# A change to a kernel

A Trainium2 kernel in raw Bass. Each change is traced through the code before it is run; then its result is given, and at the end why.

## The inputs

From the reference program:

~~~python
D_MODEL = 2048
BATCH = 1
SEQ = 256
DEPTH = 1
DEC_BATCH = 8
DEC_SEQ = 8
PAST_LEN = 2048
PAGE_SIZE = 128
E_A = D_MODEL // 2
HA = 4
DA = E_A // HA
CHUNK = 128
HB = 4
E_B = D_MODEL // 2
DV = E_B // HB
DK = DV // 2
K_B = HB * DK
GATE_RANK = 16
GATE_TAU = 16.0
GLA_CHUNK = 16
PLE_DIM = 256
EPS = 1e-6
SPLIT_SIZES = (E_A, E_A, E_A, K_B, K_B, E_B, E_B, GATE_RANK, D_MODEL, D_MODEL)
N_IN = sum(SPLIT_SIZES)
kernel_name = "hybrid_gmlp_gla_gated_merge_step"
_drawn_inputs = setup_inputs
def setup_inputs(seed: int = 0) -> dict:
    key = jax.random.key(seed)
    ks = jax.random.split(key, 20)
    f32 = jnp.float32
    nrm = lambda k, shape, scale: jax.random.normal(k, shape, f32) * scale
    return {
        "x_prompt": nrm(ks[0], (BATCH, SEQ, D_MODEL), 1.0),
        "x_sample": nrm(ks[1], (DEC_BATCH, DEC_SEQ, D_MODEL), 1.0),
        "p_prompt": nrm(ks[2], (DEPTH, BATCH, SEQ, PLE_DIM), 1.0),
        "p_sample": nrm(ks[3], (DEPTH, DEC_BATCH, DEC_SEQ, PLE_DIM), 1.0),
        "state_gla": nrm(ks[4], (DEPTH, DEC_BATCH, HB, DK, DV), 0.5),
        "g_pre": 1.0 + nrm(ks[5], (DEPTH, D_MODEL), 0.05),
        "w_in": nrm(ks[6], (DEPTH, D_MODEL, N_IN), D_MODEL ** -0.5),
        "g_v": 1.0 + nrm(ks[7], (DEPTH, E_A), 0.05),
        "w_s": nrm(ks[8], (DEPTH, HA, CHUNK, CHUNK), CHUNK ** -0.5),
        "b_s": 1.0 + nrm(ks[9], (DEPTH, HA, CHUNK), 0.1),
        "w_a2": nrm(ks[10], (DEPTH, GATE_RANK, K_B), GATE_RANK ** -0.5),
        "b_a": nrm(ks[11], (DEPTH, K_B), 0.1),
        "g_o": 1.0 + nrm(ks[12], (DEPTH, HB, DV), 0.05),
        "w_pa": nrm(ks[13], (DEPTH, E_A, D_MODEL), E_A ** -0.5),
        "w_pb": nrm(ks[14], (DEPTH, E_B, D_MODEL), E_B ** -0.5),
        "w_o": nrm(ks[15], (DEPTH, D_MODEL, D_MODEL), D_MODEL ** -0.5),
        "g_post": 1.0 + nrm(ks[16], (DEPTH, D_MODEL), 0.05),
        "w_pg": nrm(ks[17], (DEPTH, D_MODEL, D_MODEL), D_MODEL ** -0.5),
        "w_pe": nrm(ks[18], (DEPTH, PLE_DIM, D_MODEL), PLE_DIM ** -0.5),
    }
def setup_inputs(seed=0):
    import zlib
    import numpy as np
    out = dict(_drawn_inputs(seed))
    spreads = {}
    factors = {}
    for name, (base, spread) in spreads.items():
        noise = np.random.default_rng([zlib.crc32(name.encode()), seed]).standard_normal(out[name].shape)
        drawn = base * np.exp(spread * noise) if base else spread * noise
        out[name] = __import__('jax').numpy.asarray(drawn.astype(out[name].dtype))
    for name, factor in factors.items():
        out[name] = (out[name] * factor).astype(out[name].dtype)
    return out
~~~

## The kernel

This version passes the check below. Parts that the changes do not touch are left out, as marked.

~~~python
from contextlib import ExitStack, contextmanager
import concourse.bass as bass
import numpy as np
from concourse import mybir
F32, F32R, I32 = mybir.dt.float32, mybir.dt.float32r, mybir.dt.int32
ACT = mybir.ActivationFunctionType
ALU = mybir.AluOpType
P = 128
D = 2048
SEQ, CHUNK = 256, 128
DEC_B, DEC_L = 8, 8
DEC = DEC_B * DEC_L
T = SEQ + DEC
EA = EB = D // 2
HA, HB = 4, 4
WAVE = 4
DV, DK = EB // HB, EB // HB // 2
RANK, TAU, EPS = 16, 16.0, 1e-6
PLE = 256
KX = D // P
KE = EA // P
UK = 8
BLK = 32
NBLK = SEQ // BLK
MID = BLK // 2 - 1
GRP = BLK // DEC_L
S_K = 0
S_Q = S_K + HB
S_V = S_Q + HB
S_ZB = S_V + KE
S_VA = S_ZB + KE
S_ZA = S_VA + KE
S_U = S_ZA + KE
S_GATE = S_U + KE
S_WO = S_GATE + 3 * KX
S_PE = S_WO + KX
S_PG = S_PE + 2
STEPS = S_PG + KX
UNITS = 2 * STEPS
C_GPRE, C_GV, C_GO, C_BA, C_GPOST, C_PARAMS = 0, KX, KX + KE, KX + 2 * KE, KX + 2 * KE + HB, 2 * KX + 2 * KE + HB
C_ID, C_ONE, C_ATT, C_ATS, C_RESET = 0, P, 2 * P, 3 * P, 3 * P + DEC
C_LOWER = C_RESET + T
C_CONSTS = C_LOWER + 1
class Tally:
    def __init__(self, sem, value=0):
        self.sem, self.base, self.k = sem, value, 0
    @property
    def value(self):
        return self.base + self.k
    def up(self, ins):
        ins.then_inc(self.sem, 1)
        self.k += 1
    def next(self, eng, n=1):
        self.k += n
        eng.wait_ge(self.sem, self.value)
@contextmanager
def repeat(eng, n, per):
    starts = {t: t.value for t in per}
    with eng.Fori(0, n) as i:
        for t, by in per.items():
            t.base, t.k = starts[t] + by * i, 0
        yield i
        for t, by in per.items():
            assert t.k == by, (t.sem, t.k, by)
    for t, by in per.items():
        t.base, t.k = starts[t] + by * n, 0
def build(nc, A, O):
    ctx = ExitStack()
    with ctx:
        XC = 8
        XB = KX // XC
        def sem(name):
            return ctx.enter_context(nc.semaphore(name))
        KB = 1024
        start = -(-nc.sbuf_base // 64) * 64
        SMALL = 19 * KB + 256 + 512 + 32
        total = 188 * KB + SMALL
        ctx.enter_context(nc.sbuf_tensor("arena", [P, (total + start - nc.sbuf_base + 3) // 4 + 1], F32))
        def at(name, off, shape, dtype=F32):
            assert off + int(np.prod(shape[1:])) * 4 <= total, name
            return nc.alloc_sbuf_tensor_at(name, shape, dtype, offset=start + off)
        W0, XG0, M0, Y0, X0, C0 = 0, 48 * KB, 88 * KB, 128 * KB, 168 * KB, 188 * KB
        TB = T * 4
# ... lines 84 to 119 left out
        q_x = at("q_among_zeros", M0 + 7 * slot, [P, HB, DEC_B, BLK])
        oq = at("o_old_states", M0 + 5 * slot + 2 * TB, [P, DEC_B // GRP, DV])
        za_gate = at("za_gate", M0, [P, KE, T])
        va_t = at("va_tokens", Y0 + 28 * KB, [P, 2, EA])
# ... lines 124 to 132 left out
        mlo = at("m_lo", M0 + 20 * KB, [P, KX, T], F32R)
        vx_t = at("v_stacked_rows", Y0, [P, DEC_B, DV], F32R)
        kx_t = at("k_stacked_rows", Y0 + 8 * KB, [P, DEC_B, DK], F32R)
        v_ts = at("v_tokens_dec", Y0 + 12 * KB, [DEC, EB])
        att_s = at("att_dec", Y0 + 16 * KB, [DEC, HB, DEC])
# ... lines 138 to 144 left out
        AK_PARTS = ((0, 0, HB, ak_hi_0), (1, 0, HB // 2, ak_hi_1[0]), (1, HB // 2, HB, ak_hi_1[1]))
        ak_lo = at("att_and_kd_lo", Y0 + 28 * KB, [P, 2, HB, SEQ + DK], F32R)
        wr_raw = at("w_alr_raw", Y0 + 23 * KB, [P, KX, BLK])
        wr = at("w_alr_scaled", Y0 + 25 * KB, [P, KX, BLK])
        places = [at(f"state_dec{n}", o, [P, HB, DV]) for n, o in
                  enumerate((M0 + 4 * slot, M0, M0 + 4 * KB, Y0 + 17 * KB, Y0 + 24 * KB, M0 + 6 * slot))]
        s0 = [places[n] for n in (0, 1, 2, 4, 3, 5, 0, 4)]
# ... lines 152 to 175 left out
        def col(c, i):
            return par[:, c + i:c + i + 1]
        def new_tokens(x):
            return x[:, :, SEQ:T].rearrange("p h (b t) -> p b h t", t=DEC_L)
        bank = [ctx.enter_context(nc.psum_tensor(f"bank{b}", [P, 512], F32)) for b in range(8)]
        VT_STEPS = {S_V + 5: (0, 4), S_V + 7: (4, 2), S_ZB: (6, 2), S_ZB + 2: (8, 8), S_ZB + 5: (16, 8), S_ZB + 6: (24, 8)}
        KT_STEPS = {S_ZB + 3: (0, 8), S_ZB + 4: (8, 8)}
        OP_BANKS = (0, 2, 3, 4, 5, 6, 7, 1)
        PE_BANKS = ((4, 5, 6, 7), (0, 1, 2, 3), (4, 5, 6, 7), (0, 1, 2, 3))
        VAT_STEPS = (0, 0, 0, 0, 4, 4, 4, 4, 0, 3, 5, 5, 3)
        O_NORM = S_ZA + 5
        D64, D128, DDEC = NBLK, NBLK + 4, NBLK + 5
        PG_BANKS = (4, 5, 6, 7)
        SP_BANKS = (2, 3, 5, 6, 7, 4, 2, 3)
        Q_BANKS = (6, 7, 0, 1)
        NORM_BANK = 3
# ... lines 192 to 230 left out
        oq_done, oq_copied = sem("o_old_states_done"), sem("o_old_states_copied")
        kv_done, st_ready = sem("kv_done"), sem("st_ready")
        o_done, o_copied = sem("o_done"), sem("o_copied")
        ws_masked = sem("ws_masked")
# ... lines 235 to 254 left out
        r_rows = nc.dram_tensor("r_rows", (HB, T), F32, kind="Internal").ap()
        v_rows = nc.dram_tensor("v_rows", (DEC_B, 2, 2, DEC_L, EB), F32, kind="Internal").ap()
        k_rows = nc.dram_tensor("k_rows", (DEC_B, 2, 2, DEC_L, HB * DK), F32, kind="Internal").ap()
        block = ctx.enter_context(nc.Block())
        @block.sync
        def _(sp):
            def load_x(c):
                sp.dma_start(x_sb[:, XB * c:XB * c + XB, :], A["x_t"][:, XB * c:XB * c + XB, :])\
                  .then_inc(x_loaded[c], 16)
            def load_unit(u):
                sp.dma_start(raw[:, u % 4], A["w_units"][u]).then_inc(raw_loaded[u % 4], 16)
# ... lines 266 to 268 left out
            for k in (2, 3):
                half = slice(WAVE * (k % 2), WAVE * (k % 2) + WAVE)
                sp.dma_start(x_sb[:, k:k + 1, :], A["x_t"][:, k:k + 1, :]).then_inc(x_third if k == 2 else x_loaded[1], 16)
                sp.dma_start(raw[:, 1, half], A["w_units"][1][:, half]).then_inc(w_third if k == 2 else raw_loaded[1], 16)
# ... lines 273 to 284 left out
            def store_part(part, twin):
                sp.dma_start(v_rows[:, twin, part], v_parts[:, part, :].bitcast(F32)).then_inc(rows_stored, 16)
                sp.dma_start(k_rows[:, part, twin], k_parts[:, part, :].bitcast(F32)).then_inc(rows_stored, 16)
            def load_rows(h):
                rows = slice(BLK * h, BLK * h + BLK)
                sp.dma_start(vx_t[rows, :, :].bitcast(F32), v_rows[:, :, :, :, DV * h:DV * h + DV]
                             .rearrange("b m n t v -> (m n t) b v")).then_inc(rows_loaded, 16)
                sp.dma_start(kx_t[rows, :, :].bitcast(F32), k_rows[:, :, :, :, DK * h:DK * h + DK]
                             .rearrange("b m n t v -> (m n t) b v")).then_inc(rows_loaded, 16)
            turn = (S_ZB + 6) // 2
# ... lines 295 to 316 left out
        def _(act):
            sig_t, m_full_t, out_t = Tally(sig_done), Tally(m_full), Tally(out_ready)
            def copy_o_and_state(i):
                act.wait_ge(op_done, i + 1)
                act.activation(o_sb[:, i, 0:SEQ], bank[OP_BANKS[i]][:, 0:SEQ], ACT.Copy).then_inc(op_copied, 1)
                act.activation(st[:, i, :], bank[OP_BANKS[i]][:, SEQ:SEQ + DK], ACT.Copy).then_inc(op_copied, 1)
            def split_hi(s, i=None, halves=(0, 1)):
                for half in halves:
                    q = 2 * (s % 2) + half
                    turn = 16 * ((s + 2) // 2 + 1)
                    used = 2 * (s + 2) + half - 3
                    act.wait_ge(raw_loaded[q], turn if i is None else 16 * i + turn)
                    act.wait_ge(units_used, used if i is None else 4 * i + used)
                    act.activation(whi[:, q], raw[:, q], ACT.Copy).then_inc(hi_ready, 1)
# ... lines 331 to 357 left out
            def root(n, out, x):
                act.wait_ge(var_ready, n)
                act.activation(out, x, ACT.Sqrt).then_inc(r_ready, 1)
# ... lines 361 to 382 left out
            def sigmoid(s):
                act.wait_ge(acc_read, s + 1)
                sig_t.up(act.activation(sig[:, s % 2, :], tmp[:, s % 2, :], ACT.Sigmoid))
            def load_s0(b):
                act.dma_start(s0[b][:], A["s0"][b].rearrange("h d v -> d h v")).then_inc(s0_loaded[b], 16)
            def finish(b):
                act.wait_ge(st_ready, HB * (b + 1))
                act.dma_start(O["st_dec"][b].rearrange("h d v -> d h v"), s0[b][:]).then_inc(s0_stored[b], 16)
            def round_v(n):
                act.wait_ge(vt_ready, 16 * (n + 1))
                act.activation(v_hi[:, 4 * n:4 * n + 4],
                               v_t[:, :, 512 * n:512 * n + 512].rearrange("p c (i f) -> p i c f", f=P), ACT.Copy)\
                   .then_inc(vp_hi, 1)
            def round_att_and_kd(lo, hi):
                for c, h0, h1, x in AK_PARTS:
                    act.activation(x[:, :, max(lo - P * c, 0):hi - P * c], ak[:, c, h0:h1, max(lo, P * c):hi], ACT.Copy)\
                       .then_inc(ak_rounded, 1)
# ... lines 400 to 467 left out
            for b, s in enumerate(range(S_ZA, S_U)):
                if b == 0:
                    act.wait_ge(oq_done, DEC_B)
                    for g in range(2):
                        act.activation(oq[:, g, :], bank[2 + g][:, 0:DV], ACT.Copy).then_inc(oq_copied, 1)
                split_hi(s)
                if b == 0:
# ... lines 475 to 548 left out
            def round_h(k):
                act.wait_ge(h_full, k + 1)
                act.activation(mhi[:, k, :], h_sb[:, k, :], ACT.Copy).then_inc(h_rounded, 1)
# ... lines 552 to 572 left out
            def last_gate(s, b, i=None, used=None, at_=None):
                used = used or 2 * s + 2
                if s >= S_PG + 2:
                    n = S_PE + s - S_PG - 1
                    act.wait_ge(acc_read, n if i is None else 2 * i + n)
                act.wait_ge(units_used, used if i is None else 4 * i + used)
                sig_t.up(act.activation(sig[:, b, :], bank[at_ or b][:, 0:T], ACT.Sigmoid))
            def store(j):
                out_t.next(act)
                act.dma_start(O["y"][:, j, :], pe_out[:, j, :]).then_inc(out_stored, 16)
# ... lines 583 to 600 left out
        def _(dve):
# ... lines 602 to 605 left out
            out_t = Tally(out_ready)
            st_t = Tally(st_ready)
            def then(ins):
                own.up(ins)
                dve.wait_ge(dve_own, own.value)
            def low(q, ready, used):
                dve.wait_ge(hi_ready, ready)
                dve.wait_ge(units_used, used)
                dve.tensor_tensor(wlo[:, q], raw[:, q], whi[:, q].bitcast(F32), ALU.subtract).then_inc(lo_ready, 1)
            def split_lo(s, i=None):
                for half in range(2):
                    u = 2 * (s + 2) + half
                    low(2 * (s % 2) + half, *((u + 1, u - 3) if i is None else (4 * i + (u + 1), 4 * i + (u - 3))))
            def sums(s, i=None, by=4):
                dve.wait_ge(units_used, 2 * s + 2 if i is None else by * i + (2 * s + 2))
            def variance(out, src, n):
                then(dve.tensor_scalar(out, src, 1.0 / n, EPS, ALU.mult, ALU.add))
                dve.reciprocal(out, out).then_inc(var_ready, 1)
            dve.wait_ge(par_loaded, 16)
            def add_squares(c):
                dve.wait_ge(squared, c + 1)
                then(dve.tensor_tensor(squares[:, 0:2, :], squares[:, 0:2, :], squares[:, 2 * c:2 * c + 2, :], ALU.add))
# ... lines 628 to 660 left out
            def add_in_parts(parts, total, x, y):
                own.up(dve.tensor_tensor(parts[:, 0, :], x, y, ALU.add))
                then(dve.tensor_tensor(total, x, y, ALU.add))
                return dve.tensor_tensor(parts[:, 1, :], total, parts[:, 0, :].bitcast(F32), ALU.subtract)
# ... lines 665 to 668 left out
            def spans():
                prompt = [x[:, :, 0:SEQ].rearrange("p h (c t) -> p h c t", t=BLK) for x in (cum, q_mid, k_dec)]
                dec = [x[:, :, SEQ:T].rearrange("p h (c t) -> p h c t", t=DEC_L) for x in (cum, k_dec)]
                mid = prompt[0][:, :, :, MID:MID + 1].to_broadcast([P, HB, NBLK, BLK])
                end = prompt[0][:, :, :, BLK - 1:BLK].to_broadcast([P, HB, NBLK, BLK])
                end_d = dec[0][:, :, :, DEC_L - 1:DEC_L].to_broadcast([P, HB, DEC_B, DEC_L])
                dve.tensor_tensor(prompt[1], prompt[0], mid, ALU.subtract).then_inc(spans_ready, 1)
                dve.tensor_copy(q_mid[:, :, SEQ:T], cum[:, :, SEQ:T]).then_inc(spans_ready, 1)
                dve.tensor_tensor(prompt[2], end, prompt[0], ALU.subtract).then_inc(spans_ready, 1)
                dve.tensor_tensor(dec[1], end_d, dec[0], ALU.subtract).then_inc(spans_ready, 1)
# ... lines 679 to 716 left out
            def keep_decays():
                dve.wait_ge(exps_ready, 1)
                then(dve.tensor_copy(decays[:, :, 0:NBLK], ends))
                then(dve.tensor_tensor(decays[:, :, D64:D64 + 4], decays[:, :, 0:NBLK:2], decays[:, :, 1:NBLK:2], ALU.mult))
                own.up(dve.tensor_tensor(decays[:, :, D128:D128 + 1], decays[:, :, D64 + 2:D64 + 3],
                                         decays[:, :, D64 + 3:D64 + 4], ALU.mult))
                then(dve.tensor_copy(decays[:, :, DDEC:DDEC + DEC_B], ends_d))
            blk_k = k_dec[:, :, 0:SEQ].rearrange("p h (c t) -> p h c t", t=BLK)
            blk_q = q_dec[:, :, 0:SEQ].rearrange("p h (c t) -> p h c t", t=BLK)
            def decayed(out, x, d0, d1=None, step=1, positions=BLK):
                if d0 is None:
                    return dve.tensor_copy(out, x)
                n = 1 if d1 is None else len(range(d0, d1, step))
                by = decays[:, :, d0:(d0 + 1 if d1 is None else d1):step]
                if n == 1:
                    return dve.tensor_tensor(out, x, by.to_broadcast([P, HB, positions]), ALU.mult)
                by = by.rearrange("p h (c o) -> p h c o", o=1).to_broadcast([P, HB, n, positions])
                return dve.tensor_tensor(out, x, by, ALU.mult)
            def gla_inputs(t):
                if t == 1:
                    keep_decays()
                    then(dve.tensor_tensor(q_dec[:], q_dec[:], q_sb[:], ALU.mult))
                elif t == 2:
                    dve.wait_ge(exps_ready, 2)
                    dve.tensor_tensor(k_mid[:], k_mid[:], k_sb[:], ALU.mult).then_inc(gla_in, 1)
                    own.up(decayed(q_64[:, :, :, 0:BLK], blk_q[:, :, 2::4, :], None))
                    then(decayed(q_64[:, :, :, BLK:2 * BLK], blk_q[:, :, 3::4, :], 2, NBLK, 4))
                elif t == 3:
                    dve.wait_ge(exps_ready, 4)
                    dve.tensor_tensor(q_mid[:], q_mid[:], q_sb[:], ALU.mult).then_inc(gla_in, 1)
                    own.up(decayed(q_128[:, :, 0:BLK], blk_q[:, :, 4, :], None))
                    own.up(decayed(q_128[:, :, BLK:2 * BLK], blk_q[:, :, 5, :], 4))
                    then(decayed(q_128[:, :, 2 * BLK:P], q_64[:, :, 1, :], D64 + 2, positions=64))
                elif t == 4:
                    then(dve.tensor_tensor(k_dec[:], k_dec[:], k_sb[:], ALU.mult))
                    own.up(decayed(k_64[:, :, :, 0:BLK], blk_k[:, :, 0::4, :], 1, NBLK, 4))
                    then(decayed(k_64[:, :, :, BLK:2 * BLK], blk_k[:, :, 1::4, :], None))
                elif t == 5:
                    own.up(decayed(k_128[:, :, 0:2 * BLK], k_64[:, :, 0, :], D64 + 1, positions=64))
                    own.up(decayed(k_128[:, :, 2 * BLK:3 * BLK], blk_k[:, :, 2, :], 3))
                    own.up(decayed(k_128[:, :, 3 * BLK:P], blk_k[:, :, 3, :], None))
                    dve.wait_ge(dve_own, own.value)
                    decayed(k_256[:, :, 0:P], k_128[:], D128, positions=P).then_inc(gla_in, 1)
                elif t == 6:
                    decayed(k_256[:, :, P:P + 64], k_64[:, :, 1, :], D64 + 3, positions=64).then_inc(gla_in, 1)
                    decayed(k_256[:, :, P + 64:P + 96], blk_k[:, :, 6, :], 7).then_inc(gla_in, 1)
                    dve.tensor_copy(k_256[:, :, P + 96:SEQ], blk_k[:, :, 7, :]).then_inc(gla_in, 1)
            def k_dec_to_tokens(n):
                ct, pf = n // 4, n % 4
                rows, to = slice(BLK * ct, BLK * ct + BLK), slice(BLK * pf, BLK * pf + BLK)
                dve.transpose(k_ts[rows, :].rearrange("p (h f) -> p h f", f=DK)[:, :, to],
                              k_dec[to, :, SEQ + BLK * ct:SEQ + BLK * ct + BLK]).then_inc(kts_ready, 1)
            def v_dec_to_tokens(n):
                ct, pf = n // 4, n % 4
                rows, to = slice(BLK * ct, BLK * ct + BLK), slice(BLK * pf, BLK * pf + BLK)
                dve.transpose(v_ts[rows, :].rearrange("p (i f) -> p i f", f=P)[:, :, to],
                              v_sb[to, :, SEQ + BLK * ct:SEQ + BLK * ct + BLK]).then_inc(vts_ready, 1)
            def v_to_tokens(n):
                tiles, ct, pf = slice(4 * (n // 16), 4 * (n // 16) + 4), n // 4 % 4, n % 4
                rows, to = slice(BLK * ct, BLK * ct + BLK), slice(BLK * pf, BLK * pf + BLK)
                dve.transpose(v_t[rows, :, :].rearrange("p c (i f) -> p i c f", f=P)[:, tiles, :, to],
                              v_sb[to, tiles, 0:SEQ].rearrange("p i (c q t) -> p i c q t", c=2, t=BLK)[:, :, :, ct, :])\
                   .then_inc(vt_ready, 1)
            def some_v_to_tokens(s):
                if s in VT_STEPS:
                    first, n = VT_STEPS[s]
                    dve.wait_ge(acc_read, S_V + 4 if first + n <= 16 else S_V + KE)
                    for m in range(first, first + n):
                        v_to_tokens(m)
            for t, s in enumerate(range(S_V, S_ZB)):
                split_lo(s)
                sums(s)
                acc_t.up(dve.tensor_tensor(v_sb[:, t, :], bank[s % 2][:, 0:T], r, ALU.mult))
                if t == 0:
                    spans()
                else:
                    gla_inputs(t - 1)
                if t >= 6:
                    dve.wait_ge(dve_own, own.value)
                    for n in range(4 * (t - 6), 4 * (t - 6) + 4):
                        k_dec_to_tokens(n)
                some_v_to_tokens(s)
            def gate_input(s, n):
                sums(s)
                if n >= 2:
                    dve.wait_ge(gate_ready, n - 1)
                acc_t.up(dve.tensor_tensor(tmp[:, s % 2, :], bank[s % 2][:, 0:T], r, ALU.mult))
            def k_to_tokens(n):
                ct, pf = n // 4, n % 4
                rows, to = slice(BLK * ct, BLK * ct + BLK), slice(BLK * pf, BLK * pf + BLK)
                dve.transpose(ak[rows, :, :, SEQ:SEQ + DK].rearrange("p c h f -> p h c f")[:, :, :, to],
                              k_256[to, :, :].rearrange("p h (c q t) -> p h c q t", c=2, t=BLK)[:, :, :, ct, :])\
                   .then_inc(kdt_ready, 1)
            for t, s in enumerate(range(S_ZB, S_VA)):
                split_lo(s)
                gate_input(s, t)
                if t == 0:
                    dve.wait_ge(att_zeroed, 3)
                    dve.wait_ge(att_done, 1)
                    for c in range(2):
                        for g in range(4):
                            b0, b1 = BLK * g, BLK * g + BLK
                            mask = con[b0:b1, C_ATT + b0:C_ATT + b1].bitcast(I32).unsqueeze(1).to_broadcast([BLK, HB, BLK])
                            last = dve.copy_predicated(ak[b0:b1, c, :, P * c + b0:P * c + b1], mask,
                                                       bank[4][b0:b1, P * c:P * c + P]
                                                       .rearrange("p (h t) -> p h t", h=HB))
                        last.then_inc(att_masked, 1)
                    for h in range(HB):
                        r0 = DEC * (h % 2)
                        last = dve.copy_predicated(att_s[:, h, :], con[r0:r0 + DEC, C_ATS:C_ATS + DEC].bitcast(I32),
                                                   bank[3][r0:r0 + DEC, DEC * (h // 2):DEC * (h // 2) + DEC])
                    last.then_inc(att_masked, 1)
                if t == 1:
                    dve.wait_ge(acc_read, S_V + KE)
                    for n in range(2 * (P // BLK)):
                        v_dec_to_tokens(n)
                some_v_to_tokens(s)
                if s in KT_STEPS:
                    first, n = KT_STEPS[s]
                    dve.wait_ge(gla_in, 6)
                    for m in range(first, first + n):
                        k_to_tokens(m)
            def new_state(b):
                dve.wait_ge(kv_done, b + 1)
                dve.wait_ge(oq_done, b + 1)
                for h in range(HB):
                    kv = bank[4 + h][:, DV * (b % 2):DV * (b % 2) + DV]
                    st_t.up(dve.scalar_tensor_tensor(s0[b][:, h, :], s0[b][:, h, :],
                                                     decays[:, h, DDEC + b:DDEC + b + 1], kv, ALU.mult, ALU.add))
            def va_to_tokens(n):
                tiles = slice(4 * (n // 16), 4 * (n // 16) + 4)
                pf, ct = n // 4 % 4, n % 4
                rows, to = slice(BLK * pf, BLK * pf + BLK), slice(BLK * ct, BLK * ct + BLK)
                x = va_sb[rows, tiles, 0:SEQ].rearrange("p i (c t) -> p i c t", t=BLK)[:, :, ct::4, :]
                dst = va_t[to, :, :].rearrange("p c (i f) -> p i c f", f=P)
                dve.transpose(dst[:, tiles, :, rows], x).then_inc(vat_ready, 1)
            def some_to_tokens(step):
                if VAT_STEPS[step]:
                    dve.wait_ge(acc_read, S_VA + (4 if step < KE else KE))
                for n in range(sum(VAT_STEPS[:step]), sum(VAT_STEPS[:step + 1])):
                    va_to_tokens(n)
            for c, s in enumerate(range(S_VA, S_ZA)):
                if c >= 2:
                    new_state(c - 2)
                some_to_tokens(c)
                split_lo(s)
                sums(s)
                acc_t.up(dve.tensor_tensor(va_sb[:, c, :], bank[s % 2][:, 0:T], r, ALU.mult))
            cv_s = cv[:].rearrange("p i (b s) -> p i b s", s=DEC_L)
            sum_s = sp_sb[:, :, SEQ:T].rearrange("p i (b t) -> p i b t", t=DEC_L)
            part_s = sp_part[:].rearrange("p i (b t) -> p i b t", t=DEC_L)
            def spatial_dec(positions):
                for n in positions:
                    x = cv_s[:, :, :, n:n + 1].to_broadcast([P, KE, DEC_B, DEC_L - n])
                    w = wb[:, n, :, n:].unsqueeze(2).to_broadcast([P, KE, DEC_B, DEC_L - n])
                    if n == 0:
                        then(dve.tensor_tensor(sum_s, x, w, ALU.mult))
                    else:
                        then(dve.tensor_tensor(part_s[:, :, :, n:], x, w, ALU.mult))
                        then(dve.tensor_tensor(sum_s[:, :, :, n:], sum_s[:, :, :, n:], part_s[:, :, :, n:], ALU.add))
            for b, s in enumerate(range(S_ZA, S_U)):
                if b < 2:
                    new_state(DEC_B - 2 + b)
                if b < 5:
                    some_to_tokens(KE + b)
                split_lo(s)
                if b == 0:
                    dve.wait_ge(sum_done, 2)
                    variance(tmp[:, 2, 0:DEC + 2], bank[2][:, 0:DEC + 2], EA)
                gate_input(s, KE + b)
                if s == O_NORM:
                    dve.wait_ge(sum_done, 3)
                    variance(r_heads[:, :], bank[4][:, 0:T], DV)
                if b == 1:
                    dve.wait_ge(r_ready, 2)
                    then(dve.tensor_tensor(cv[:], va_sb[:, :, SEQ:T], tmp[:, 2, 0:DEC].unsqueeze(1).to_broadcast([P, KE, DEC]),
                                           ALU.mult))
                    dve.tensor_tensor(cv[:], cv[:], par[:, C_GV:C_GV + KE].unsqueeze(2).to_broadcast([P, KE, DEC]), ALU.mult)\
                       .then_inc(va_normed, 1)
                if b >= 4:
                    dve.wait_ge(sp_done, b // 2 - 1)
                    for c in range(2):
                        i = 2 * (b - 4) + c
                        h = i // 2
                        dve.scalar_tensor_tensor(sp_sb[:, i, 0:SEQ].rearrange("p (c t) -> p c t", t=CHUNK),
                                                 bank[SP_BANKS[i]][:, 0:SEQ].rearrange("p (c t) -> p c t", t=CHUNK), col(C_GV, i),
                                                 bs[:, h:h + 1, :].to_broadcast([P, 2, CHUNK]), ALU.mult, ALU.add)\
                           .then_inc(sp_read, 1)
                if b == 4:
                    dve.wait_ge(va_normed, 1)
                    dve.wait_ge(wb_loaded, 16)
                    spatial_dec(range(0, 3))
                if b == 5:
                    spatial_dec(range(3, 5))
                if b == 6:
                    spatial_dec(range(5, DEC_L))
                    dve.tensor_tensor(sum_s, sum_s, wb[:, DEC_L].unsqueeze(2).to_broadcast([P, KE, DEC_B, DEC_L]), ALU.add)\
                       .then_inc(sp_dec_ready, 1)
            def y_low(j):
                dve.wait_ge(y_rounded, 2 * j + 1)
                dve.tensor_tensor(ylo[0][:, j, :], tmp[:, 2 + j % 2, :], yhi[0][:, j, :].bitcast(F32), ALU.subtract)\
                   .then_inc(y_split, 1)
                dve.wait_ge(y_rounded, 2 * j + 2)
                dve.scalar_tensor_tensor(ylo[1][:, j, :], o_sb[:, j, :], col(C_GO, j), yhi[1][:, j, :].bitcast(F32),
                                         ALU.mult, ALU.subtract).then_inc(y_split, 1)
            dve.wait_ge(gate_ready, 2 * KE)
            dve.wait_ge(samples_gated, 1)
            for j, s in enumerate(range(S_U, S_GATE)):
                split_lo(s)
                sums(s)
                if j >= 2:
                    dve.wait_ge(y_full, j - 1)
                acc_t.up(dve.tensor_tensor(tmp[:, j % 2, :], bank[s % 2][:, 0:T], r, ALU.mult))
                dve.wait_ge(branch_gated, j + 1)
                if j >= 2:
                    dve.wait_ge(y_split, 2 * j - 2)
                dve.wait_ge(acc_read, acc_t.value)
                dve.tensor_tensor(tmp[:, 2 + j % 2, :], tmp[:, j % 2, :], za_gate[:, j, :], ALU.mult).then_inc(y_full, 1)
                if j:
                    y_low(j - 1)
            y_low(KE - 1)
            dve.wait_ge(y_full, KE)
            dve.wait_ge(y_split, 2 * KE)
            with repeat(dve, KX // 2, {acc_t: 6, sig_t: 4, own: 2, m_full_t: 2, m_round_t: 2}) as i:
                for b in range(2):
                    for g in range(3):
                        n = 3 * b + g
                        for half in range(2):
                            u = 2 * (S_GATE + n + 2) + half
                            low(2 * (n % 2) + half, 12 * i + (u + 1), 12 * i + (u - 3))
                        sums(S_GATE + n, i, 12)
                        if g < 2:
                            acc_t.up(dve.tensor_tensor(tmp[:, g, :], bank[n % 2][:, 0:T], r, ALU.mult))
                    sig_t.next(dve, 2)
                    own.up(dve.tensor_tensor(tmp[:, 2, :], bank[2][:, 0:T], sig[:, 0, :], ALU.mult))
                    acc_t.up(dve.tensor_tensor(tmp[:, 3, :], bank[3][:, 0:T], sig[:, 1, :], ALU.mult))
                    dve.wait_ge(acc_read, acc_t.value)
                    m_full_t.up(dve.tensor_tensor(tmp[:, 2, :], tmp[:, 2, :], tmp[:, 3, :], ALU.add))
                    m_round_t.next(dve)
                    dve.tensor_tensor(mlo[:, 2 * i + b, :], tmp[:, 2, :], mhi[:, 2 * i + b, :].bitcast(F32),
                                      ALU.subtract).then_inc(m_split, 1)
# ... lines 958 to 985 left out
            def h_norm(k):
                dve.scalar_tensor_tensor(mo_sb[:, k, :], mo_sb[:, k, :], col(C_GPOST, k), r, ALU.mult, ALU.mult)\
                   .then_inc(hn_ready, 1)
            def h_add(k):
                if k % 4 == 0:
                    dve.wait_ge(xr_loaded[k // 4], 16)
                dve.wait_ge(hn_ready, k + 1)
                dve.tensor_tensor(h_sb[:, k, :], h_sb[:, k, :], mo_sb[:, k, :], ALU.add).then_inc(h_full, 1)
            def h_low(k):
                dve.wait_ge(h_rounded, k + 1)
                dve.tensor_tensor(mlo[:, k, :], h_sb[:, k, :], mhi[:, k, :].bitcast(F32), ALU.subtract)\
                   .then_inc(h_split, 1)
# ... lines 998 to 1015 left out
            def output(j, b, pe_j=None):
                sig_t.next(dve)
                acc_t.up(dve.tensor_tensor(tmp[:, b, :], sig[:, b, :], pe_out[:, j, :] if pe_j is None else pe_j, ALU.mult))
                dve.wait_ge(acc_read, acc_t.value)
                out_t.up(dve.tensor_tensor(pe_out[:, j, :], tmp[:, b, :], h_sb[:, j, :], ALU.add))
                dve.wait_ge(out_ready, out_t.value)
# ... lines 1022 to 1035 left out
            def then(ins):
                own.up(ins)
                pool.wait_ge(pool_own, own.value)
# ... lines 1039 to 1053 left out
            def gate(n, out):
                pool.wait_ge(sig_done, n + 1)
                pool.tensor_tensor(out, tmp[:, n % 2, :], sig[:, n % 2, :], ALU.mult).then_inc(gate_ready, 1)
            def split_v(first, n):
                pool.wait_ge(vp_hi, first // 4 + 1)
                x = v_t[:, :, P * first:P * (first + n)].rearrange("p c (i f) -> p c i f", f=P)
                lo = v_lo[:, :, P * first:P * (first + n)].rearrange("p c (i f) -> p c i f", f=P)
                hi = v_hi[:, first:first + n].rearrange("p i c f -> p c i f")
                pool.tensor_tensor(lo, x, hi.bitcast(F32), ALU.subtract).then_inc(vp_lo, 1)
            def split_att_and_kd(n, lo, hi):
                for m, (c, h0, h1, x) in enumerate(AK_PARTS):
                    pool.wait_ge(ak_rounded, n + m + 1)
                    a, b = max(lo, P * c), hi
                    pool.tensor_tensor(ak_lo[:, c, h0:h1, a:b], ak[:, c, h0:h1, a:b],
                                       x[:, :, a - P * c:b - P * c].bitcast(F32), ALU.subtract).then_inc(ak_split, 1)
# ... lines 1069 to 1127 left out
        def _(pe):
            def product(acc, q, hi, lo, k0, first, last, used=True, wait_k=None):
                for k in range(UK):
                    if wait_k is not None:
                        pe.wait_ge(wait_k, k0 + k + 1)
                    h, l = whi[:, q, k, :], wlo[:, q, k, :]
                    pe.matmul(acc, h, hi[:, k0 + k, :], start=first and k == 0, stop=False)
                    pe.matmul(acc, h, lo[:, k0 + k, :], start=False, stop=False)
                    m = pe.matmul(acc, l, hi[:, k0 + k, :], start=False, stop=last and k == UK - 1)
                m.then_inc(units_used, 1)
            def ready(u, i=None, by=4):
                pe.wait_ge(lo_ready, u + 1 if i is None else by * i + (u + 1))
            def step(s, hi, lo, i=None, by=2, free=None, wait_k=None, acc=None):
                if free is not False:
                    n = s - 1 if free is None else free
                    pe.wait_ge(acc_read, n if i is None else by * i + n)
                acc = acc or bank[s % 2]
                for half in range(2):
                    ready(2 * s + half, i, 2 * by)
                    product(acc[:, 0:T], 2 * (s % 2) + half, hi, lo, UK * half, half == 0, half == 1,
                            wait_k=wait_k)
            def sum_parts(acc, parts):
                pe.matmul(acc, ones_r[:], parts[:, 0, :], start=True, stop=False)
                return pe.matmul(acc, ones_r[:], parts[:, 1, :], start=False, stop=True)
            def sum_partitions(acc, x):
                return pe.matmul(acc, ones, x, start=True, stop=True)
            def three(acc, h, l, hi, lo, first, last):
                pe.matmul(acc, h, hi, start=first, stop=False)
                pe.matmul(acc, h, lo, start=False, stop=False)
                return pe.matmul(acc, l, hi, start=False, stop=last)
            pe.wait_ge(att_zeroed, 1)
            for n in range(5):
                pe.matmul(bank[7][:, 0:2 * P].rearrange("p (h t) -> p h t", h=2), ak[:, 1, 0, P:SEQ], ak[:, 1, 0:2, P:SEQ],
                          start=True, stop=True)
            def rank_parts():
                groups = P // BLK
                for k0 in range(0, KX, groups):
                    for g in range(groups):
                        m = pe.matmul(bank[4][BLK * g:BLK * (g + 1), 0:T], wr[:, k0 + g, :], x_sb[:, k0 + g, :],
                                      start=k0 == 0, stop=k0 == KX - groups)
                return m
            for c in range(XC):
                for k in (2 * c, 2 * c + 1):
                    blocks = range(WAVE * (k % 2), WAVE * (k % 2) + WAVE)
                    if k == 0:
                        pe.wait_ge(x_first_rounded, 1)
                    else:
                        pe.wait_ge(x_rounded, k)
                    if k in (0, 2):
                        pe.wait_ge(hi_half, c + 1)
                    else:
                        pe.wait_ge(hi_ready, c + 1)
                    for n, w in enumerate(blocks):
                        pe.matmul(bank[n][:, 0:T], whi[:, c % 4, w, :], xhi[:, k, :], start=k == 0, stop=False)
                    pe.wait_ge(x_split, k + 1)
                    for n, w in enumerate(blocks):
                        pe.matmul(bank[n][:, 0:T], whi[:, c % 4, w, :], xlo[:, k, :], start=False, stop=False)
                    if k in (0, 2):
                        pe.wait_ge(lo_half, c + 1)
                    else:
                        pe.wait_ge(lo_ready, c + 1)
                    for n, w in enumerate(blocks):
                        m = pe.matmul(bank[n][:, 0:T], wlo[:, c % 4, w, :], xhi[:, k, :], start=False, stop=k == KX - 1)
                m.then_inc(units_used, 1)
            pe.wait_ge(alrw_ready, 1)
            rank_parts().then_inc(alr_done, 1)
            pe.wait_ge(consts_loaded, 16 * 4)
            pe.wait_ge(sq_ready, 1)
            pe.wait_ge(ones_set, 1)
            sum_parts(bank[5][:, 0:T], sq_parts).then_inc(sum_done, 1)
            for s in range(S_Q, S_V):
                n = s - S_Q
                if n < 2:
                    step(s, xhi, xlo, acc=bank[Q_BANKS[n]], free=False)
                else:
                    step(s, xhi, xlo, acc=bank[Q_BANKS[n]], free=S_Q)
                if n == 1:
                    pe.wait_ge(alr_ready, 1)
                    pe.wait_ge(wa_split, 1)
                    pe.wait_ge(acc_read, S_Q)
                    for h in range(HB):
                        for w in (wa_hi, wa_lo):
                            m = pe.matmul(bank[2 + h][:, 0:T], w[:, DK * h:DK * h + DK], alr_hl[:, :], start=w is wa_hi,
                                          stop=w is wa_lo)
                    m.then_inc(logits_done, 1)
            with repeat(pe, KE // 2, {}) as i:
                for b in range(2):
                    step(S_V + b, xhi, xlo, i)
            def o_and_state(i):
                h, dv = i // 2, slice(P * i, P * i + P)
                for c in range(2):
                    acc = bank[OP_BANKS[i]][:, P * c:SEQ + DK]
                    x_hi = ak_hi_1[h // 2][:, h % 2, :] if c else ak_hi_0[:, h, :]
                    x_lo = ak_lo[:, c, h, P * c:SEQ + DK]
                    pe.matmul(acc, v_hi[:, i, c, :], x_hi, start=c == 0, stop=False, skip_group_check=True)
                    pe.matmul(acc, v_hi[:, i, c, :], x_lo, start=False, stop=False, skip_group_check=True)
                    m = pe.matmul(acc, v_lo[:, c, dv], x_hi, start=False, stop=c == 1, skip_group_check=True)
                m.then_inc(op_done, 1)
            for t, s in enumerate(range(S_ZB, S_VA)):
                step(s, xhi, xlo)
                if t == 0:
                    pe.wait_ge(gla_in, 6)
                    for h in range(HB):
                        pe.matmul(bank[2][:, P * h:P * h + P], k_128[:, h, :], q_128[:, h, :], start=True, stop=True)
                    for h in range(HB):
                        for c in range(2):
                            pe.matmul(bank[7][64 * c:64 * c + 64, 64 * h:64 * h + 64], k_64[:, h, c, :], q_64[:, h, c, :],
                                      start=True, stop=True)
                    for h in range(HB):
                        r0 = DEC * (h % 2)
                        pe.matmul(bank[3][r0:r0 + DEC, DEC * (h // 2):DEC * (h // 2) + DEC], k_mid[:, h, SEQ:T],
                                  q_mid[:, h, SEQ:T], start=True, stop=True)
                    for h in range(HB):
                        for g in range(4):
                            t0 = P * (g % 2) + 2 * BLK * (g // 2)
                            pe.matmul(bank[6][BLK * g:BLK * g + BLK, BLK * h:BLK * h + BLK], k_dec[:, h, t0:t0 + BLK],
                                      q_dec[:, h, t0 + BLK:t0 + 2 * BLK], start=True, stop=True)
                    for c in range(2):
                        for h in range(HB):
                            for g in range(4):
                                t0, c0 = P * c + BLK * g, P * c + BLK * h
                                m = pe.matmul(bank[4][BLK * g:BLK * g + BLK, c0:c0 + BLK], k_mid[:, h, t0:t0 + BLK],
                                              q_mid[:, h, t0:t0 + BLK], start=True, stop=True)
                    m.then_inc(att_done, 1)
                if t == 7:
                    pe.wait_ge(ak_split, 6)
                    pe.wait_ge(acc_read, S_VA - 1)
                    for i in range(KE):
                        if i in (0, 4, 6):
                            pe.wait_ge(vp_lo, {0: 1, 4: 2, 6: 3}[i])
                        if i == KE - 1:
                            pe.wait_ge(acc_read, S_VA)
                        o_and_state(i)
            def sequences(b0):
                for b in (b0, b0 + 1):
                    for h in range(HB):
                        rows = slice(BLK * h, BLK * h + BLK)
                        m = pe.matmul(bank[4 + h][:, DV * (b % 2):DV * (b % 2) + DV], kx_t[rows, b, :], vx_t[rows, b, :],
                                      start=True, stop=True)
                    m.then_inc(kv_done, 1)
                if b0 == 0:
                    for g in range(2):
                        for h in range(HB):
                            pe.matmul(bank[2 + g][BLK * h:BLK * h + BLK, 0:DV],
                                      att_s[BLK * g:BLK * g + BLK, h, BLK * g:BLK * g + BLK],
                                      v_ts[BLK * g:BLK * g + BLK, DV * h:DV * h + DV], start=True, stop=False,
                                      skip_group_check=True)
                for b in (b0, b0 + 1):
                    pe.wait_ge(s0_loaded[b], 16)
                    for h in range(HB):
                        m = pe.matmul(bank[2 + b // GRP][BLK * h:BLK * h + BLK, 0:DV], q_x[:, h, b, :],
                                      s0[b][:, h, :], start=False, stop=b % GRP == GRP - 1, skip_group_check=True)
                    m.then_inc(oq_done, 1)
            for c, s in enumerate(range(S_VA, S_ZA)):
                if c < 2:
                    pe.wait_ge(op_copied, 2 * KE if c else 2)
                step(s, xhi, xlo)
                if c == 1:
                    pe.wait_ge(rows_loaded, 16 * 2 * HB)
                    pe.wait_ge(vts_ready, 2 * (P // BLK))
                    pe.wait_ge(q_ready, GRP)
                if c % 2:
                    if c > 1:
                        pe.wait_ge(st_ready, HB * (c - 1))
                    sequences(c - 1)
            for b, s in enumerate(range(S_ZA, S_U)):
                step(s, xhi, xlo)
                if b == 0:
                    pe.wait_ge(sq_ready, 2)
                    pe.wait_ge(oq_copied, 2)
                    sum_partitions(bank[2][:, 0:DEC], v_sum[:, SEQ:T])
                    for t in range(2):
                        m = pe.matmul(bank[2][:, DEC + t:DEC + t + 1], v_sum[:, P * t:P * t + P], ones[:, 0:1], start=True,
                                      stop=True)
                    m.then_inc(sum_done, 1)
                    for i in range(2):
                        for g in range(2):
                            m = pe.transpose(bank[3][:, P * (2 * i + g):P * (2 * i + g) + P], oq[:, g, P * i:P * i + P], ident)
                    m.then_inc(o_done, 1)
                if b == 4:
                    pe.wait_ge(o_squared, HB)
                    pe.wait_ge(st_ready, HB * DEC_B)
                    for h in range(HB):
                        m = pe.matmul(bank[4][BLK * h:BLK * h + BLK, 0:T], ones[:, 0:BLK], o_sum[:, h, :], start=True,
                                      stop=True)
                    m.then_inc(sum_done, 1)
                if b in (4, 6):
                    if b == 4:
                        pe.wait_ge(vat_ready, sum(VAT_STEPS))
                        pe.wait_ge(ws_scaled, 2)
                        pe.wait_ge(o_copied, 2)
                    else:
                        pe.wait_ge(sp_read, 2)
                        pe.wait_ge(var_ready, 3)
                    for i in range(2 * (b - 4), 2 * (b - 4) + 4):
                        for t in range(2):
                            m = pe.matmul(bank[SP_BANKS[i]][:, P * t:P * t + P], va_t[:, t, P * i:P * i + P],
                                          (wst if t else ws_0)[:, i // 2, :], start=True, stop=True)
                    m.then_inc(sp_done, 1)
            for j, s in enumerate(range(S_U, S_GATE)):
                step(s, xhi, xlo)
            with repeat(pe, KX // 2, {}) as i:
                for b in range(2):
                    for g in range(2):
                        step(S_GATE + 3 * b + g, xhi, xlo, i, 6)
                    s = S_GATE + 3 * b + 2
                    pe.wait_ge(y_split, 2 * KE)
                    pe.wait_ge(acc_read, 6 * i + (s - 1))
                    for half in range(2):
                        ready(2 * s + half, i, 12)
                        product(bank[2 + half][:, 0:T], 2 * (s % 2) + half, yhi[half], ylo[half], 0, True, True)
            step(S_WO, mhi, mlo, wait_k=m_split)
            step(S_WO + 1, mhi, mlo)
            with repeat(pe, KX // 2 - 1, {}) as i:
                for b in range(2):
                    step(S_WO + 2 + b, mhi, mlo, i)
            pe.wait_ge(p_split, 1)
            for n in range(4):
                if n == 1:
                    pe.wait_ge(acc_read, S_PE)
                ready(2 * S_PE + n)
                for c in range(4 if n < 3 else 3):
                    if n == 0 and c == 3:
                        pe.wait_ge(sum_last, 1)
                        pe.wait_ge(ones_set, 1)
                        sum_parts(bank[NORM_BANK][:, 0:T], last_parts).then_inc(sum_done, 1)
                    if n >= 2:
                        pe.wait_ge(pe_read, 4 * (n - 2) + c + 1)
                    if n == 1 and PE_BANKS[n][c] == NORM_BANK:
                        pe.wait_ge(last_sum_read, 1)
                    for k in range(PLE // P):
                        m = three(bank[PE_BANKS[n][c]][:, 0:T], whi[:, n, 2 * c + k, :], wlo[:, n, 2 * c + k, :],
                                  p_hi[:, k, :], p_lo[:, k, :], k == 0, k == PLE // P - 1)
                m.then_inc(units_used, 1)
            for c in range(KX // 2):
                for k in (2 * c, 2 * c + 1):
                    w = range(WAVE * (k % 2), WAVE * (k % 2) + WAVE)
                    pe.wait_ge(h_rounded, k + 1)
                    pe.wait_ge(hi_ready, 2 * S_PG + c + 1)
                    for n in range(WAVE):
                        if k == 0:
                            pe.wait_ge(pe_read, 9 + n)
                        pe.matmul(bank[PG_BANKS[n]][:, 0:T], whi[:, c % 4, w[n], :], mhi[:, k, :], start=k == 0, stop=False)
                    pe.wait_ge(h_split, k + 1)
                    for n in range(WAVE):
                        pe.matmul(bank[PG_BANKS[n]][:, 0:T], whi[:, c % 4, w[n], :], mlo[:, k, :], start=False, stop=False)
                    pe.wait_ge(lo_ready, 2 * S_PG + c + 1)
                    for n in range(WAVE):
                        m = pe.matmul(bank[PG_BANKS[n]][:, 0:T], wlo[:, c % 4, w[n], :], mhi[:, k, :], start=False,
                                      stop=k == KX - 1)
                m.then_inc(units_used, 1)
            pe.wait_ge(pe_read, 15)
            for b in range(2):
                step(S_PG + WAVE + b, mhi, mlo, free=False)
            with repeat(pe, KX // 2 - 3, {}) as i:
                for b in range(2):
                    step(S_PG + WAVE + 2 + b, mhi, mlo, i, free=S_PE + WAVE + 1 + b)
            pe.wait_ge(last_kept, 2)
            for k in range(PLE // P):
                m = three(bank[2][:, 0:T], last_hi[:, k, :], last_lo[:, k, :], p_hi[:, k, :], p_lo[:, k, :], k == 0,
                          k == PLE // P - 1)
            m.then_inc(last_done, 1)
def columns():
    sizes = (EA, EA, EA, HB * DK, HB * DK, EB, EB, RANK, D, D)
    u, va, za, q, k, vb, zb, lr, ma, mb = np.cumsum((0,) + sizes[:-1]).tolist()
    order = [s + P * i for s, n in ((k, HB), (q, HB), (vb, KE), (zb, KE), (va, KE), (za, KE), (u, KE)) for i in range(n)]
    return order, lr, ma, mb
def constants():
    c = np.zeros((P, C_CONSTS), np.float32)
    c[:, C_ID:C_ID + P] = np.eye(P)
    c[:, C_ONE:C_ONE + P] = 1
    s, t = np.mgrid[0:P, 0:P]
    c[:, C_ATT:C_ATT + P] = (s // BLK == t // BLK) & (t >= s)
    s, t = np.mgrid[0:DEC, 0:DEC]
    c[:, C_ATS:C_ATS + DEC] = np.tile((s // DEC_L == t // DEC_L) & (t >= s), (P // DEC, 1))
    c[:, C_RESET:C_RESET + T] = 1
    c[:, C_RESET:C_RESET + SEQ:BLK] = 0
    c[:, C_RESET + SEQ:C_RESET + T:DEC_L] = 0
    c[:, C_LOWER] = np.where(np.arange(P) % BLK < RANK, 0, -1)
    return c
def kernel(**inputs):
# ... lines 1409 to 1412 left out
    def tokens_last(prompt, sample):
        x = np.concatenate([prompt.reshape(SEQ, -1), sample.reshape(DEC, -1)])
        return np.ascontiguousarray(x.reshape(T, -1, P).transpose(2, 1, 0))
# ... lines 1416 to 1419 left out
    def add(w, c):
        for k in range(0, w.shape[0], UK * P):
            units[at[0]] = w[k:k + UK * P, c:c + P].reshape(UK, P, P).transpose(1, 0, 2)
            at[0] += 1
    def add_wave(w, cols):
        for u in range(KX // 2):
            rows = w[2 * u * P:2 * (u + 1) * P].reshape(2, P, -1)
            for k in range(2):
                for n, c in enumerate(cols):
                    units[at[0], :, WAVE * k + n] = rows[k][:, c:c + P]
            at[0] += 1
    add_wave(w_in, order[:WAVE])
# ... lines 1432 to 1463 left out
    }
    outs = {"y": (P, KX, T), "st_prompt": (KE, P, DK), "st_dec": (DEC_B, HB, DK, DV), "cv": (KE, P, DEC)}
    nc = _bacc.Bacc("TRN2", target_bir_lowering=False, num_devices=1)
    A = {n: nc.dram_tensor(f"in_{n}", v.shape, F32, kind="ExternalInput").ap() for n, v in arrays.items()}
    O = {n: nc.dram_tensor(f"out_{n}", s, F32, kind="ExternalOutput").ap() for n, s in outs.items()}
# ... lines 1469 to 1471 left out
    return (
        y[:SEQ].reshape(1, SEQ, D),
        y[SEQ:].reshape(DEC_B, DEC_L, D),
        got["out_st_prompt"].reshape(HB, DV, DK).transpose(0, 2, 1)[None, None],
        got["out_st_dec"][None],
        got["out_cv"].transpose(2, 0, 1).reshape(1, DEC_B, DEC_L, EA),
    )
~~~

## The check

Each version is built for the chip and then run in the instruction-level simulator with its race detector on. The run must end, and the outputs must be finite and agree with the reference within bounds. A version can fail by a data race, a semaphore race, a deadlock, NaN or inf, wrong values, a read of memory that it has not written, or a refusal by the build. The simulator fills memory that was never written with NaN and refuses most reads of bytes that still belong to an earlier tile.

## Change 1, to the kernel above

~~~diff
--- before.py
+++ after.py
@@ -1259,12 +1259,6 @@
                             pe.wait_ge(acc_read, S_VA)
                         o_and_state(i)
             def sequences(b0):
-                for b in (b0, b0 + 1):
-                    for h in range(HB):
-                        rows = slice(BLK * h, BLK * h + BLK)
-                        m = pe.matmul(bank[4 + h][:, DV * (b % 2):DV * (b % 2) + DV], kx_t[rows, b, :], vx_t[rows, b, :],
-                                      start=True, stop=True)
-                    m.then_inc(kv_done, 1)
                 if b0 == 0:
                     for g in range(2):
                         for h in range(HB):
@@ -1278,6 +1272,14 @@
                         m = pe.matmul(bank[2 + b // GRP][BLK * h:BLK * h + BLK, 0:DV], q_x[:, h, b, :],
                                       s0[b][:, h, :], start=False, stop=b % GRP == GRP - 1, skip_group_check=True)
                     m.then_inc(oq_done, 1)
+                if b0:
+                    pe.wait_ge(st_ready, HB * b0)
+                for b in (b0, b0 + 1):
+                    for h in range(HB):
+                        rows = slice(BLK * h, BLK * h + BLK)
+                        m = pe.matmul(bank[4 + h][:, DV * (b % 2):DV * (b % 2) + DV], kx_t[rows, b, :], vx_t[rows, b, :],
+                                      start=True, stop=True)
+                    m.then_inc(kv_done, 1)
             for c, s in enumerate(range(S_VA, S_ZA)):
                 if c < 2:
                     pe.wait_ge(op_copied, 2 * KE if c else 2)
@@ -1287,8 +1289,6 @@
                     pe.wait_ge(vts_ready, 2 * (P // BLK))
                     pe.wait_ge(q_ready, GRP)
                 if c % 2:
-                    if c > 1:
-                        pe.wait_ge(st_ready, HB * (c - 1))
                     sequences(c - 1)
             for b, s in enumerate(range(S_ZA, S_U)):
                 step(s, xhi, xlo)
~~~

### Trace

1. The hunks, in order.
 - Hunk 1 removes from the top of `sequences(b0)` the kv loop: matmuls into banks 4 to 7, half `DV * (b % 2)`, reading `kx_t` and `vx_t`, incrementing `kv_done`.
 - Hunk 2 puts the same loop after the `oq_done` loop, preceded by `if b0: pe.wait_ge(st_ready, HB * b0)`.
 - Hunk 3 removes `if c > 1: pe.wait_ge(st_ready, HB * (c - 1))` before `sequences(c - 1)`.

2. Values of the moved wait. Calls come at c = 1, 3, 5, 7 with b0 = 0, 2, 4, 6. The old wait at c = 3 was `HB * 2 = 8`; the new one is `HB * b0 = 8`. At c = 5 both are 16, at c = 7 both 24. The value is the same; only the oq matmuls now precede it.

3. Does the consumer deadlock? `new_state(b)` waits `kv_done >= b + 1` and `oq_done >= b + 1`, then increments `st_ready` four times. For b0 = 2, PE waits for `st_ready >= 8`, which needs new_state(0) and new_state(1). Those need `kv_done >= 2` and `oq_done >= 2`, both given by sequences(0). DVE runs `new_state(c - 2)` at c = 2 and c = 3, ahead of `split_lo` and `acc_t.up` of those steps. PE's step at c = 3 needs `lo_ready` for units made by split_lo two steps earlier, and the wait follows that step. No cycle there.

4. Can PE's oq matmuls now need something later? They wait `s0_loaded[b] >= 16`. The slots are `s0 = [places[n] for n in (0, 1, 2, 4, 3, 5, 0, 4)]`, so b = 6 reuses s0[0]'s place and b = 7 reuses s0[3]'s place. Their loads must follow `finish(0)` and `finish(3)`, which need `st_ready >= 4` and `>= 16`. At c = 7, sequences(6) waits on s0_loaded[6] and [7] before waiting on `st_ready >= 24`. new_state(3) runs at DVE c = 5 and depends on sequences(2), already issued. So s0[7]'s load needs no increment made later in sequences(6). The ACT lines that issue the loads are left out; they can depend on `st_ready` up to the values sequences(4) permits, namely 24, which DVE reaches at c = 7 without sequences(6).

5. Bank 4 to 7 halves: who used them before? In sequences(0), kv writes banks 4 to 7 with no st_ready wait, as before; `op_copied >= 2 * KE` at c = 1 covers the earlier o_and_state banks. For b0 = 2, b = 2 overwrites half 0 read by new_state(0), b = 3 half 1 read by new_state(1); `st_ready >= 8` precedes both. The same engine-bank concern holds: all DVE reads of banks 4 to 7 issued so far are done at that wait, and new_state(2) cannot begin before kv_done 3.

6. A finer question: new_state(2) starts reading bank 4 half 0 after `kv_done >= 3` while PE writes b = 3 into half 1 of bank 4. The Trainium skill's PSUM page says a TensorE write and a VectorE read on one bank and quadrant at once raise a collision. Before the change, did anything block this? new_state(2) also waited `oq_done >= 3`, and the first oq_done of a call was issued after both kv matmul groups; matmuls complete in program order by the TensorE page. So oq_done 3 implied that all of b = 2 and b = 3 kv writes were complete.

7. After the change `oq_done` reaches 3 and 4 before either kv group. new_state(2) is then released by `kv_done = 3`, raised on the last matmul of b = 2. The next PE instructions, b = 3, h = 0..3, write `bank[4 + h][:, DV:2*DV]` with no wait between. DVE's h = 0 instruction reads `bank[4][:, 0:DV]`, all four quadrants. DV = 256, so both halves are 1 KiB of the same 2 KiB bank.

8. Does anything else delay DVE? The only waits in new_state are `kv_done` and `oq_done`. For b0 = 0, new_state(0) at c = 2 follows DVE's work of c = 1; `kv_done` 1 can find DVE parked there. PE after kv_done 1 writes bank 4, 5, 6, 7 for b = 1 while DVE reads banks 4 to 7 in the same order. No semaphore orders these, and bytes differ but bank and quadrants are shared.

9. `start=True` on the b = 1 matmul clears written bits of the bank, not data, so half 0 keeps its values. The oq accumulation in banks 2 and 3 is untouched by the move. The s0 overwrite by new_state(b) still waits for `oq_done >= b + 1`, so reads of old s0 are ordered.

10. Forecast: counts agree, no cycle appears, and values would be right. The fault is the lost ordering between the odd sequence's kv write and new_state's read of the even one in the same banks: a PSUM bank conflict that nothing orders, present on each of the four calls. A race detector that counts bank conflicts should report it first.

Verdict before the run: it fails with a data race (chance of passing: 10 in 100).

### Result

The version failed with a data race.

~~~text
PsumBankConflict: PSUM bank conflict (core 0): DVE READ(bank4) and the earlier PE WRITE(bank4) both use PSUM bank 4, partitions 0-31, and nothing orders them: the earlier instruction is PE instruction #1412 and engine DVE is only synchronized with PE instructions through #1411.
Prior Instruction I-4028 :  PE Matmult out=[dt.float32@bank4_set+256:[[512, 128], [1, 256]]] in=[dt.float32r@v_stacked_rows_98_set+256:[[2048, 32], [1, 256]], dt.float32r@k_stacked_rows_99_set+128:[[1024, 32], [1, 128]]] start_tensor_calc=True stop_tensor_calc=True tile_size=(32, 128) tile_position=(0, 0) 
Current Instruction I-1671 : DVE TensorScalarPtr wait:S[o_old_states_done]>=1 out=[dt.float32@state_dec0_113_set:[[1024, 128], [1, 256]]] in=[dt.float32@state_dec0_113_set:[[1024, 128], [1, 256]], dt.float32@decays_136_set+13:[[96, 128], [1, 1]], dt.float32@bank4_set:[[512, 128], [1, 256]]] op0=AluOpType.mult reverse0=False op1=AluOpType.add reverse1=False apply_transpose=False is_tensor_scalar_addr=False is_scalar_tensor_tensor=True is_tensor_tensor_scan=False negate_second_output=False  update:S[st_ready]++1
~~~

## Trying a fix

Step 7 found it: PE #1412 is the `b = 1`, `h = 0` write at bank4+256; I-1671, `new_state(0)`, is synchronized only through #1411. The repair makes `new_state` wait for its pair's second `kv_done`, keeping the moved loop.

~~~diff
--- before.py
+++ after.py
@@ -838,5 +838,5 @@
                         k_to_tokens(m)
             def new_state(b):
-                dve.wait_ge(kv_done, b + 1)
+                dve.wait_ge(kv_done, 2 * (b // 2) + 2)
                 dve.wait_ge(oq_done, b + 1)
                 for h in range(HB):
~~~

The waits become 2, 2, 4, 4, 6, 6, 8, 8, so every read of banks 4 to 7 follows both writes of its pair, and `st_ready` holds back the next pair. No cycle appears: each pair needs only earlier states. The remaining risk is a left-out line that relied on `oq_done` to mean the kv reads of `vx_t` and `kx_t` had ended; that is possible but less likely. Chance of passing: 83 in 100.

The patched version passed the check.

The run confirms that the patched wait orders each pair's kv writes before `new_state` reads, and that the simulator meets no deadlock or hidden second fault; the patched version was not run on a chip. It cures the fault and keeps the moved loop. Given up is only the overlap of an even state's update with the odd kv writes, which was the conflict where both use one bank and quadrant and is allowed where the banks differ. The forecast's doubt about `oq_done` was a guess at left-out lines.

## Why change 1 failed

By the Trainium skill's PSUM page, two engines may not use one bank and quadrant at once, even on disjoint bytes. Before the change, `dve.wait_ge(oq_done, b + 1)` supplied the order, since a call's oq matmuls followed both of its kv groups. On a chip, accesses that overlap in time raise an error, and the read mostly returns wrong data (not run).

The trace in hindsight. The cause was reached. Steps 6 and 7 decided it by asking what had ordered the odd kv write before the change; step 8 placed it on b = 0 and b = 1, the pair in the message. These three hold. Step 4 rested partly on left-out ACT lines; the patched version keeps the moved loop and runs to the end, so the simulator meets no deadlock there. "each of the four calls" in step 10 follows from the code, but the message shows only the first. Its "values would be right" does not hold on a chip when the conflicting accesses overlap in time.

To carry over. When matmul groups are reordered on TensorE, check which reader relied on a later group's semaphore to cover an earlier group's writes, counting other columns of the same PSUM bank and quadrant as conflicts.
